# A change to a kernel

A Trainium2 kernel in raw Bass. Each change is traced through the code before it is run; then its result is given, and at the end why.

## The inputs

From the reference program:

~~~python
D_MODEL = 2048
BATCH = 1
SEQ = 256
DEPTH = 1
HEAD_DIM = 128
N_MIX_HEADS = D_MODEL // HEAD_DIM
NSA_HEADS = N_MIX_HEADS // 2
NSA_KV_GROUPS = 2
NSA_HPG = NSA_HEADS // NSA_KV_GROUPS
NSA_CMP_STRIDE = 16
NSA_CMP_LEN = 2 * NSA_CMP_STRIDE
NSA_SEL_BLOCK = 64
NSA_TOPN = 16
NSA_WINDOW = 512
NSA_FORCE_BONUS = 1.0e4
MOBA_HEADS = N_MIX_HEADS - NSA_HEADS
MOBA_BLOCK = 256
MOBA_TOPK = 3
Q_BLK = 64
MEM_LEN = 256
XA_HEADS = 4
XA_DIM = 128
PEER_HEADS = 8
PEER_NKEYS = 128
PEER_NEXPERTS = PEER_NKEYS * PEER_NKEYS
PEER_QDIM = 256
PEER_TOPK = 16
PEER_TOK_BLK = 128
DN_ALPHA = (2 * DEPTH) ** 0.25
DN_BETA = (8 * DEPTH) ** -0.25
LN_EPS = 1e-5
NSA_Q_COLS = NSA_HEADS * HEAD_DIM
NSA_KV_COLS = NSA_KV_GROUPS * HEAD_DIM
NSA_GATE_COLS = NSA_HEADS * 3
MOBA_COLS = MOBA_HEADS * HEAD_DIM
IN_SPLITS = [NSA_Q_COLS] + [NSA_KV_COLS] * 6 + [NSA_GATE_COLS] + [MOBA_COLS] * 3
IN_COLS = sum(IN_SPLITS)
kernel_name = 'nsa_moba_peer_deepnorm_hybrid'
def setup_inputs(seed: int = 0) -> dict:
    key = jax.random.key(seed)
    ks = jax.random.split(key, 24)
    nrm = lambda k, shape, s: jax.random.normal(k, shape, jnp.float32) * s
    L = DEPTH
    return {
        'x': nrm(ks[0], (BATCH, SEQ, D_MODEL), 1.0),
        'mem': nrm(ks[1], (BATCH, MEM_LEN, D_MODEL), 1.0),
        'w_in': nrm(ks[2], (L, D_MODEL, IN_COLS), D_MODEL ** -0.5),
        'cmp_pe_k': nrm(ks[3], (L, NSA_CMP_LEN, HEAD_DIM), 0.1),
        'cmp_w1_k': nrm(ks[4], (L, NSA_CMP_LEN, HEAD_DIM, HEAD_DIM), (NSA_CMP_LEN * HEAD_DIM) ** -0.5),
        'cmp_w2_k': nrm(ks[5], (L, HEAD_DIM, HEAD_DIM), HEAD_DIM ** -0.5),
        'cmp_pe_v': nrm(ks[6], (L, NSA_CMP_LEN, HEAD_DIM), 0.1),
        'cmp_w1_v': nrm(ks[7], (L, NSA_CMP_LEN, HEAD_DIM, HEAD_DIM), (NSA_CMP_LEN * HEAD_DIM) ** -0.5),
        'cmp_w2_v': nrm(ks[8], (L, HEAD_DIM, HEAD_DIM), HEAD_DIM ** -0.5),
        'w_out': nrm(ks[9], (L, NSA_Q_COLS + MOBA_COLS, D_MODEL), DN_BETA * (NSA_Q_COLS + MOBA_COLS) ** -0.5),
        'ln1_g': 1.0 + nrm(ks[10], (L, D_MODEL), 0.01),
        'ln1_b': nrm(ks[11], (L, D_MODEL), 0.01),
        'xa_wq': nrm(ks[12], (L, D_MODEL, XA_HEADS * XA_DIM), D_MODEL ** -0.5),
        'xa_wkv': nrm(ks[13], (L, D_MODEL, 2 * XA_HEADS * XA_DIM), D_MODEL ** -0.5),
        'xa_wo': nrm(ks[14], (L, XA_HEADS * XA_DIM, D_MODEL), DN_BETA * (XA_HEADS * XA_DIM) ** -0.5),
        'ln2_g': 1.0 + nrm(ks[15], (L, D_MODEL), 0.01),
        'ln2_b': nrm(ks[16], (L, D_MODEL), 0.01),
        'peer_wq': nrm(ks[17], (L, D_MODEL, PEER_HEADS * PEER_QDIM), D_MODEL ** -0.5),
        'peer_subkeys': nrm(ks[18], (L, PEER_HEADS, 2, PEER_NKEYS, PEER_QDIM // 2), (PEER_QDIM // 2) ** -0.5),
        'peer_u': nrm(ks[19], (L, PEER_NEXPERTS, D_MODEL), D_MODEL ** -0.5),
        'peer_v': nrm(ks[20], (L, PEER_NEXPERTS, D_MODEL), DN_BETA),
        'ln3_g': 1.0 + nrm(ks[21], (L, D_MODEL), 0.01),
        'ln3_b': nrm(ks[22], (L, D_MODEL), 0.01),
    }
def setup_inputs(seed=0):
    import zlib
    import numpy as np
    out = dict(_drawn_inputs(seed))
    spreads = {}
    factors = {'cmp_pe_k': 7.832, 'ln3_g': 5.529, 'ln3_b': 5.651}
    for name, (base, spread) in spreads.items():
        noise = np.random.default_rng([zlib.crc32(name.encode()), seed]).standard_normal(out[name].shape)
        drawn = base * np.exp(spread * noise) if base else spread * noise
        out[name] = __import__('jax').numpy.asarray(drawn.astype(out[name].dtype))
    for name, factor in factors.items():
        out[name] = (out[name] * factor).astype(out[name].dtype)
    return out
~~~

## The kernel

This version passes the check below. Parts that the changes do not touch are left out, as marked.

~~~python
from contextlib import ExitStack
import concourse.bass as bass
from concourse import mybir
F32 = mybir.dt.float32
F32R = mybir.dt.float32r
U32 = mybir.dt.uint32
ALU = mybir.AluOpType
ACT = mybir.ActivationFunctionType
AX_X = mybir.AxisListType.X
P = 128
T = 256
TT = T // P
D = 2048
KO = D // P
NQ = D // 512
HD = 128
NSA_H, MOBA_H, GROUPS = 8, 8, 2
CMP_STRIDE, CMP_LEN = 16, 32
N_CMP = T // CMP_STRIDE - 1
XA_H = 4
PEER_H, NKEYS, TOPK = 8, 128, 16
SCALE = float(HD) ** -0.5
ALPHA = 2.0 ** 0.25
EPS = 1e-5
MASKED = -1.0e30
TAKEN = -3.0e38
SLOPES = [2.0 ** (-(i + 1) / 2.0) for i in range(16)]
S_KC = 0
S_W1K = 8
S_NQ = 10
S_W1V = 18
S_GATE = 20
S_V = 21
S_MQK = 33
S_WOUT = 49
S_XK = 65
S_XV = 69
S_XQ = 73
S_XO = 77
S_PQ = 81
EARLY_G = 3
S_U0 = 97
S_V0 = S_U0 + 8 * EARLY_G
S_PEER = S_V0 + 8 * EARLY_G
GROUPS_P = 16
LATE_G = GROUPS_P - EARLY_G
PER_G = 16
N_SLOTS = S_PEER + LATE_G * PER_G
R = 4
AHEAD = R - 1
N_NQ, N_GATE, N_MQK, N_XK, N_XQ, N_PQ, N_U = 8, 16, 17, 33, 37, 41, 57
B_KS, B_KW, B_NQ, B_MQ = 0, 2, 4, 12
A_X = 4
A_MIX = A_X + 4
A_MEM = A_MIX + 4
A_H1 = A_MEM + 8
A_XO = A_H1 + XA_H
A_H2 = A_XO + 8
UNITS = 24
QUAD = 4
STAGE_T = 16
SQ = STAGE_T // QUAD
N_STAGE = T // STAGE_T
LAPS = 2
LAP_Q = T // QUAD // LAPS
LAP_S = LAP_Q // SQ
class Steps:
    def __init__(self, eng, sem):
        self.eng, self.sem, self.n = eng, sem, 0
    def done(self, ins):
        ins.then_inc(self.sem, 1)
        self.n += 1
    def settle(self):
        self.eng.wait_ge(self.sem, self.n)
def build(nc, a):
    with ExitStack() as ctx:
        def sb(name, shape, dt=F32, c=ctx):
            return c.enter_context(nc.sbuf_tensor(name, shape, dt))
        def sem(name):
            return ctx.enter_context(nc.semaphore(name))
        bank = [ctx.enter_context(nc.psum_tensor(f"bank{i}", [P, 512], F32)) for i in range(8)]
# ... lines 82 to 92 left out
        with ExitStack() as c0:
            CW = T + 16
# ... lines 95 to 137 left out
        with ExitStack() as c2:
            early = sb("early", [P, 8 * EARLY_G, T], c=c2)
            with ExitStack() as c3:
                idxT = sb("idxT", [P, 3, T], c=c3)
                iota_row = sb("iota_row", [P, P], c=c3)
                with ExitStack() as c4:
                    pq = sb("pq", [P, 16, T], c=c4)
                    sc = sb("sc", [P, 16, P], c=c4)
                    sv = sb("sv", [P, 16, TOPK], c=c4)
                    si = sb("si", [P, 16, TOPK], U32, c4)
                    sif = sb("sif", [P, 16, TOPK], F32, c4)
                    tv = sb("tv", [P, PEER_H, TOPK], c=c4)
                    tj = sb("tj", [P, PEER_H, TOPK], U32, c4)
                    tji = sb("tji", [P, 2, PEER_H, TOPK], U32, c4)
                    tjf = sb("tjf", [P, 2, PEER_H, TOPK], F32, c4)
                    pick = sb("pick", [P, TT, 3, PEER_H, TOPK], c=c4)
                    gsum = sb("gsum", [P, PEER_H], c=c4)
                with ExitStack() as c4:
                    oh1 = sb("oh1", [P, 2, QUAD, P], c=c4)
                    oh2 = sb("oh2", [P, 2, QUAD, P], c=c4)
                    stage = sb("stage", [P, 2, P, STAGE_T], c=c4)
            with ExitStack() as c3:
                w_hi = sb("w_hi", [P, 8, T], F32R, c3)
                w_lo = sb("w_lo", [P, 8, T], F32R, c3)
                gbuf = sb("gbuf", [P, 2, N_STAGE, 4, STAGE_T], F32, c3)
                ga = sb("ga", [P, 2, T], c=c3)
                wt = sb("wt", [P, 2, T], c=c3)
        with ExitStack() as c2:
            subk_gap = sb("subk_gap", [P, 16, T], c=c2)
            subk = sb("subk", [P, 16, P], c=c2)
        with ExitStack() as c2:
            gb3 = sb("gb3", [P, 2, D], c=c2)
        cand = pq[:, 0:8, :].rearrange("p h (i j) -> p h i j", i=TOPK)
        hot = pq[:, 8:16, :].rearrange("p h (i j) -> p h i j", i=TOPK)
        landed = [sem(f"landed{r}") for r in range(R)]
        hi_ready = sem("hi_ready")
        lo_ready = sem("lo_ready")
        slots_done = sem("slots_done")
        tb_out = sem("tb_out")
# ... lines 177 to 228 left out
        xp_ready = sem("xp_ready")
        xt_done = sem("xt_done")
        xt_out = sem("xt_out")
        xo_done = sem("xo_done")
        key_psum = sem("key_psum")
        key_out = sem("key_out")
        tv_ready = sem("tv_ready")
        te_done = sem("te_done")
        pick_ready = sem("pick_ready")
        idx_psum = sem("idx_psum")
        idx_out = sem("idx_out")
        oh1_ready = sem("oh1_ready")
        oh2_ready = sem("oh2_ready")
# ... lines 242 to 249 left out
        gdram = nc.dram_tensor("gate_matrix", (P, N_STAGE, P, STAGE_T), F32, kind="Internal").ap()
        block = ctx.enter_context(nc.Block())
        @block.sync
        def _(sp):
# ... lines 254 to 258 left out
            with sp.Fori(0, rounds) as i:
                for r in range(R):
                    sp.wait_ge(lo_ready, i * R + (r + 1))
                    sp.dma_start(ring_raw[:, r, :], a["stream"][i * R + (R + r)]).then_inc(landed[r], 16)
            for s in range(R + rounds * R, N_SLOTS):
                sp.wait_ge(lo_ready, s - R + 1)
                sp.dma_start(ring_raw[:, s % R, :], a["stream"][s]).then_inc(landed[s % R], 16)
            for j in range(NQ):
# ... lines 267 to 271 left out
        def _(pool):
# ... lines 273 to 309 left out
            pool.dma_start(subk[:], a["subkT"]).then_inc(subk_landed, 16)
            pool.iota(iota_row[:], [[1, P]], base=0, channel_multiplier=0, allow_small_or_imprecise_dtypes=True).then_inc(consts, 1)
            pool.wait_ge(lo_ready, S_U0 + AHEAD)
            with pool.Fori(0, 2 * EARLY_G) as i:
                for k in range(4):
                    s = S_U0 + AHEAD + k
                    pool.wait_ge(hi_ready, i * 4 + (s + 1))
                    pool.tensor_tensor(ring_lo[:, s % R, :], ring_raw[:, s % R, :], ring_hi[:, s % R, :].bitcast(F32),
                                       ALU.subtract).then_inc(lo_ready, 1)
            for b in range(2):
                pool.wait_ge(stage_out[b], 16 * (N_STAGE // 2))
            def load_gates(first_key, b):
                pool.dma_start(gbuf[:, b], gdram[:, :, bass.ds(first_key, 4), :]).then_inc(g_landed[b], 16)
# ... lines 323 to 329 left out
                pool.dma_start(gb3[:, j, :], a[name].partition_broadcast(P)).then_inc(gb_landed, 16)
        @block.tensor
        def _(pe):
            PASSES = ((0, 0), (0, 1), (1, 0))
            ring = (ring_hi, ring_lo)
            act = (actT_hi, actT_lo)
            def block_slot(s, n, lap=None, fresh=None):
                pe.wait_ge(lo_ready, s + 1 if lap is None else lap + (s + 1))
                for k in range(KO):
                    if fresh and k % 4 == 0:
                        pe.wait_ge(act_lo, fresh[k // 4])
                    for i, (w, x) in enumerate(PASSES):
                        last = pe.matmul(bank[n % 2][:, 0:T], ring[w][:, s % R, k * P:(k + 1) * P], act[x][:, k, :],
                                         start=(k == 0 and i == 0), stop=(k == KO - 1 and i == 2))
                last.then_inc(slots_done, 1)
            def row_slot(s, q, nq, outs, fresh=None):
                r = s % R
                pe.wait_ge(lo_ready, s + 1)
                if fresh:
                    pe.wait_ge(act_lo, fresh)
                for t in range(TT):
                    for j in range(4):
                        k = 4 * q + j
                        for n, (x, w) in enumerate(PASSES):
                            last = pe.matmul(outs[t][:, :], act[x][:, k, t * P:(t + 1) * P],
                                             ring[w][:, r, j * 512:(j + 1) * 512],
                                             start=(q == 0 and j == 0 and n == 0),
                                             stop=(q == nq - 1 and j == 3 and n == 2))
                last.then_inc(slots_done, 1)
            def pair(m):
                return bank[2 + 2 * (m % 2)], bank[3 + 2 * (m % 2)]
            for n in range(8):
                if n >= 2:
                    pe.wait_ge(tb_out, n - 1)
                block_slot(S_KC + n, n, fresh=(1, 2, 3, 4) if n == 0 else None)
            def compress(kv):
                out = bank[6 + kv]
                pe.wait_ge(blocks_lo, kv + 1)
                for half in range(2):
                    s = (S_W1K, S_W1V)[kv] + half
                    pe.wait_ge(lo_ready, s + 1)
                    for j in range(16):
                        l = 16 * half + j
# ... lines 373 to 420 left out
            def scores(u):
                qb, kb, _, _ = units[u]
                out = bank[4 + u % 2]
                pe.matmul(out[:, 0:P], qkT[:, qb, 0:P], qkT[:, kb, 0:P], start=True, stop=True)
                pe.matmul(out[:, P:384], qkT[:, qb, P:T], qkT[:, kb, :], start=True, stop=True).then_inc(s_ready, 1)
            def turn(u):
                pe.wait_ge(p_ready, 2 * (u + 1))
                if u >= 2:
                    pe.wait_ge(pt_out, u - 1)
                for i in range(3):
                    last = pe.transpose(bank[6 + u % 2][:, i * P:(i + 1) * P], z[:, u % 2, i * P:(i + 1) * P], ident[:])
                last.then_inc(pt_done, 1)
# ... lines 433 to 448 left out
            def moba_blocks(upto):
                nonlocal done
                while done < min(upto, 2 * MOBA_H):
                    pe.wait_ge(tb_out, N_MQK + done - 1)
                    block_slot(S_MQK + done, N_MQK + done)
                    done += 1
# ... lines 455 to 480 left out
            def turn_residual(kq, banks, ready):
                pe.wait_ge(ln_ready, ready)
                for t in range(TT):
                    for i in range(4):
                        k = 4 * kq + i
                        last = pe.transpose(bank[banks[t]][:, i * P:(i + 1) * P], hres[:, t, k * P:(k + 1) * P], ident[:])
                    last.then_inc(ht_done, 1)
# ... lines 488 to 529 left out
            for b in range(16):
                pe.wait_ge(tb_out, N_PQ + b - 1)
                block_slot(S_PQ + b, N_PQ + b, fresh=[A_XO + 2 * (q + 1) for q in range(4)] if b == 0 else None)
            pe.wait_ge(tb_out, N_U)
            pe.wait_ge(dve_nb, 16)
            pe.wait_ge(subk_landed, 16)
            for t in (1, 0):
                for b in range(16):
                    last = pe.matmul(bank[4 * (1 - t) + b // 4][:, (b % 4) * P:(b % 4 + 1) * P], pq[:, b, t * P:(t + 1) * P],
                                     subk[:, b, :], start=True, stop=True)
                last.then_inc(key_psum, 1)
            pe.wait_ge(key_out, 4)
            with pe.Fori(0, 4) as i:
                for k in range(4):
                    pe.wait_ge(tb_out, i * 4 + (N_U + k - 1))
                    block_slot(S_U0 + k, N_U + k, lap=i * 4)
            for t in range(TT):
                pe.wait_ge(pick_ready, t + 1)
                for c in range(3):
                    last = pe.transpose(bank[2 + t][:, c * P:(c + 1) * P], pick[:, t, c].rearrange("p h k -> p (h k)"), ident[:])
                last.then_inc(idx_psum, 1)
            pe.sem_inc(g_mm, 2)
            with pe.Fori(0, LAPS) as i:
                for q in range(LAP_Q):
                    n = i * LAP_Q + q
                    pe.wait_ge(oh1_ready, n + 1)
                    pe.wait_ge(oh2_ready, n + 1)
                    pe.wait_ge(g_out, n + 1)
                    for j in range(QUAD):
                        last = pe.matmul(bank[4 + q % 4][:, j * P:(j + 1) * P], oh2[:, q % 2, j, :], oh1[:, q % 2, j, :],
                                         start=True, stop=True)
                    last.then_inc(g_mm, 1)
                    if q % 8 == 7:
                        k = q // 8
                        pe.wait_ge(tb_out, i * 4 + (N_U + 16 + k - 1))
                        block_slot(S_U0 + 16 + k, N_U + 16 + k, lap=i * 4)
            w_part = (w_hi, w_lo)
            def weigh_experts(g, s, lap, chunk0, m0):
                for j in range(NQ):
                    outs = pair(j)
                    pe.wait_ge(dve_nb, g * 8 + (m0 + 2 * (j - 1)))
                    for half in range(2):
                        s0 = s + 2 * j + half
                        pe.wait_ge(lo_ready, g * lap + (s0 + 1))
                        for c4 in range(4):
                            c = 4 * half + c4
                            if j == 0:
                                pe.wait_ge(w_ready, g * 8 + (chunk0 + c + 1))
                            for t in range(TT):
                                for n, (x, w) in enumerate(PASSES):
                                    last = pe.matmul(outs[t][:, :], w_part[x][:, c, t * P:(t + 1) * P],
                                                     ring[w][:, s0 % R, c4 * 512:(c4 + 1) * 512],
                                                     start=(c == 0 and n == 0), stop=(c == 7 and n == 2))
                        last.then_inc(slots_done, 1)
            with pe.Fori(0, EARLY_G) as g:
                weigh_experts(g, S_V0, 8, 0, 16)
            with pe.Fori(0, LATE_G) as g:
                for c in range(8):
                    pe.wait_ge(tb_out, g * 8 + (N_U + 8 * EARLY_G + c - 1))
                    block_slot(S_PEER + c, N_U + c, lap=g * PER_G)
                weigh_experts(g, S_PEER + 8, PER_G, 8 * EARLY_G, 16 + 8 * EARLY_G)
        @block.scalar
        def _(act):
            st = Steps(act, act_step)
            def high(s, lap=None):
                r, laps = s % R, 16 * (s // R + 1)
                act.wait_ge(landed[r], laps if lap is None else lap * (16 // R) + laps)
                if lap is not None:
                    act.wait_ge(slots_done, lap + (s - AHEAD))
                elif s >= R:
                    act.wait_ge(slots_done, s - AHEAD)
                act.copy(ring_hi[:, r, :], ring_raw[:, r, :]).then_inc(hi_ready, 1)
            def deviation(n):
                act.wait_ge(var_ready, n)
                act.activation(rstd[:], rstd[:], ACT.Sqrt).then_inc(rstd_ready, 1)
            def rows_out(s, m, dst):
                act.wait_ge(slots_done, s + 1)
                for t in range(TT):
                    act.copy(dst(t), bank[2 + 2 * (m % 2) + t][:, :]).then_inc(act_nb, 1)
            def block_out(s, n, dst, scale=None, lap=None):
                act.wait_ge(slots_done, s + 1 if lap is None else lap + (s + 1))
                if scale is None:
                    ins = act.copy(dst, bank[n % 2][:, 0:T])
                else:
                    ins = act.mul(dst, bank[n % 2][:, 0:T], scale)
                ins.then_inc(tb_out, 1)
# ... lines 616 to 626 left out
            def blocks_high(kv):
                act.wait_ge(blocks_ready, kv + 1)
                act.copy(blocks_hl[:, :, 0, :], blocks[:]).then_inc(blocks_hi, 1)
            def hidden(kv):
                act.wait_ge(slots_done, (S_W1K, S_W1V)[kv] + 2)
                act.copy(hpart[:, kv, :], bank[6 + kv][:, 32:64]).then_inc(hid_part, 1)
                act.wait_ge(hid_sum, kv + 1)
                act.activation(hidT[:, kv, :], hpart[:, kv, :], ACT.Gelu_apprx_tanh).then_inc(hid_ready, 1)
# ... lines 635 to 668 left out
            def exponentials(u):
                act.wait_ge(nm_ready, u + 1)
                for t, (c0, c1) in enumerate(((0, P), (P, 384))):
                    act.activation(z[:, u % 2, c0:c1], z[:, u % 2, c0:c1], ACT.Exp, bias=nm[:, u % 2, t:t + 1],
                                   accum_out=rs[:, u % 2, t:t + 1]).then_inc(e_done, 1)
            def turned_out(u):
                act.wait_ge(pt_done, u + 1)
                if u >= 2:
                    act.wait_ge(pv_done, u - 1)
                act.copy(pT[:, u % 2, :], bank[6 + u % 2][:, 0:384]).then_inc(pt_out, 1)
            def out_of_bank(u):
                h, i, kind = units[u][2], u // 3, u % 3
                if kind:
                    act.wait_ge(pv_done, u + 1)
                    act.copy(heads[:, h, :], bank[3 if kind == 2 else 2][:, 0:T]).then_inc(head_out, 1)
            done = 0
            def moba_blocks(upto):
                nonlocal done
                while done < min(upto, 2 * MOBA_H):
                    high(S_MQK + done + AHEAD)
                    block_out(S_MQK + done, N_MQK + done, qkT[:, B_MQ + done, :], SCALE if done % 2 == 0 else None)
                    done += 1
            moba_blocks(1)
            for u in range(UNITS + 2):
                if u < UNITS:
                    exponentials(u)
                    moba_blocks(3 + (2 * u + 2) // 3)
                if 1 <= u <= UNITS:
                    turned_out(u - 1)
                if u >= 2:
                    out_of_bank(u - 2)
            act.wait_ge(slots_done, S_WOUT)
            for k in range(4):
                q = slice(4 * k, 4 * k + 4)
                act.wait_ge(head_out, 16)
                act.copy(actT_hi[:, q, :], heads[:, q, :]).then_inc(act_hi, 1)
            for s in range(S_WOUT, S_XK):
                high(s + AHEAD)
                if s >= S_XK - 4:
                    k = s - (S_XK - 4)
                    q = slice(4 * k, 4 * k + 4)
                    act.wait_ge(mem_landed, 16)
                    act.wait_ge(slots_done, s + 1)
                    act.copy(actT_hi[:, q, :], mem_raw[:, q, :]).then_inc(act_hi, 1)
            high(S_XK + AHEAD)
# ... lines 714 to 718 left out
            def residual_high(kq, first):
                for t in range(TT):
                    act.wait_ge(ht_done, first + 2 * kq + t + 1)
                    act.copy(actT_hi[:, 4 * kq:4 * kq + 4, t * P:(t + 1) * P],
                             bank[HT_BANKS[kq % 2][t]][:].rearrange("p (k t) -> p k t", k=4)).then_inc(act_hi, 1)
            for q in range(4):
                high(S_XV + q + AHEAD)
                act.wait_ge(slots_done, S_XV + q + 1)
                residual_high(q, 0)
            rows_out(S_XV + 3, 7, lambda t: xv[:, t, :])
# ... lines 729 to 745 left out
            deviation(2)
            act.wait_ge(slots_done, S_PQ)
            for q in range(4):
                residual_high(q, 8)
# ... lines 750 to 753 left out
            for i in range(4):
                act.copy(sc[:, 4 * i:4 * i + 4, :].rearrange("p b k -> p (b k)"), bank[i][:, :]).then_inc(key_out, 1)
            def early_activation(s, n, e, lap):
                high(s + AHEAD, lap)
                act.wait_ge(slots_done, lap + (s + 1))
                act.activation(early[:, e, :], bank[n % 2][:, 0:T], ACT.Gelu_apprx_tanh).then_inc(tb_out, 1)
            with act.Fori(0, 4) as i:
                for k in range(4):
                    early_activation(S_U0 + k, N_U + k, i * 4 + k, i * 4)
            for t in range(TT):
                act.wait_ge(tv_ready, t + 1)
                act.activation(pick[:, t, 2], tv[:], ACT.Exp).then_inc(te_done, 1)
            for t in range(TT):
                act.wait_ge(idx_psum, t + 1)
                act.copy(idxT[:, :, t * P:(t + 1) * P], bank[2 + t][:, 0:384].rearrange("p (c t) -> p c t", c=3)).then_inc(idx_out, 1)
            act.sem_inc(g_out, 4)
            for i in range(LAPS):
                for q in range(LAP_Q):
# ... lines 772 to 777 left out
                    act.copy(stage[:, b, :, q4 * QUAD:(q4 + 1) * QUAD],
                             bank[4 + q % 4][:].rearrange("p (t k) -> p k t", t=QUAD)).then_inc(g_out, 1)
                    if q4 == SQ - 1:
                        act.wait_ge(g_out, n + 5)
                        act.dma_start(gdram[:, sn], stage[:, b]).then_inc(stage_out[b], 16)
                    if q % 8 == 7:
                        k = 16 + 4 * i + q // 8
                        early_activation(S_U0 + k, N_U + k, k, 0)
            with act.Fori(0, EARLY_G) as g:
                for j in range(8):
                    high(S_V0 + j + AHEAD, g * 8)
            def experts(g, last):
                for j in range(PER_G):
                    s0 = S_PEER + j
                    if not (last and j + AHEAD >= PER_G):
                        high(s0 + AHEAD, g * PER_G)
                    if j < 8:
                        act.wait_ge(slots_done, g * PER_G + (s0 + 1))
                        act.wait_ge(w_mul, g * 8 + (8 * EARLY_G + j - 1))
                        act.activation(ga[:, j % 2, :], bank[(N_U + j) % 2][:, 0:T], ACT.Gelu_apprx_tanh).then_inc(tb_out, 1)
            with act.Fori(0, LATE_G - 1) as g:
                experts(g, False)
# ... lines 800 to 802 left out
        def _(dve):
            st = Steps(dve, dve_step)
            def low(s, lap=None):
                r = s % R
                dve.wait_ge(hi_ready, s + 1 if lap is None else lap + (s + 1))
                dve.tensor_tensor(ring_lo[:, r, :], ring_raw[:, r, :], ring_hi[:, r, :].bitcast(F32),
                                  ALU.subtract).then_inc(lo_ready, 1)
            def part(ap, src):
                return dve.tensor_tensor(ap[1], src, ap[0].bitcast(F32), ALU.subtract)
# ... lines 812 to 821 left out
            def blocks_sum(kv):
                dve.wait_ge(const_landed, 32)
                for g in range(GROUPS):
                    src = cmpT[:, 2 * kv + g, 0:CW]
                    windows = bass.AP(src.tensor, src.offset, [src.ap[0], [1, CMP_LEN], [CMP_STRIDE, 16]])
                    ins = dve.tensor_tensor(blocks[:, :, 16 * g:16 * g + 16], windows,
                                            pe_raw[:, kv, :].unsqueeze(2).broadcast_to([P, CMP_LEN, 16]), ALU.add)
                    st.done(ins)
                st.settle()
                dve.sem_inc(blocks_ready, 1)
            def blocks_low(kv):
                dve.wait_ge(blocks_hi, kv + 1)
                part((blocks_hl[:, :, 0, :], blocks_hl[:, :, 1, :]), blocks[:]).then_inc(blocks_lo, 1)
            def hidden_sum(kv):
                dve.wait_ge(hid_part, kv + 1)
                dve.tensor_tensor(hpart[:, kv, :], hpart[:, kv, :], bank[6 + kv][:, 0:32], ALU.add).then_inc(hid_sum, 1)
# ... lines 838 to 896 left out
            def biased(u):
                h = units[u][2]
                slope = SLOPES[2 * h] if h < NSA_H else SLOPES[2 * (h - NSA_H) + 1]
                dve.wait_ge(s_ready, u + 1)
                if u >= 2:
                    dve.wait_ge(pt_done, u - 1)
                dve.scalar_tensor_tensor(out=z[:, u % 2, :], in0=dist[:], scalar=slope, in1=bank[4 + u % 2][:, 0:384],
                                         op0=ALU.mult, op1=ALU.add).then_inc(z_done, 1)
                dve.wait_ge(z_done, u + 1)
                for t, (c0, c1) in enumerate(((0, P), (P, 384))):
                    ins = dve.tensor_reduce(nm[:, u % 2, t:t + 1], z[:, u % 2, c0:c1], AX_X, ALU.max, negate=True)
                ins.then_inc(nm_ready, 1)
            def normed(u):
                h = units[u][2]
                dve.wait_ge(e_done, 2 * (u + 1))
                if u >= 2:
                    dve.wait_ge(p_ready, 2 * (u - 1))
                ins = dve.reciprocal(rr[:, u % 2, :], rs[:, u % 2, :])
                if h < NSA_H:
                    st.done(ins)
                    st.settle()
                    ins = dve.tensor_tensor(rr[:, u % 2, :], rr[:, u % 2, :], gates[:, :, h, 1 + u % 3], ALU.mult)
                ins.then_inc(r_ready, 1)
            done = 0
            def moba_blocks(upto):
                nonlocal done
                while done < min(upto, 2 * MOBA_H):
                    low(S_MQK + done + AHEAD)
                    done += 1
# ... lines 926 to 932 left out
            def add_rows(s, bank0, j, scale, nb, stat):
                for t in range(TT):
                    h = hres[:, t, j * 512:(j + 1) * 512]
                    dve.scalar_tensor_tensor(out=h, in0=h, scalar=scale, in1=bank[bank0 + t][:, :], op0=ALU.mult,
                                             op1=ALU.add).then_inc(dve_nb, 1)
                if stat:
                    dve.wait_ge(dve_nb, nb)
                    for t in range(TT):
                        st.done(dve.bn_stats(stats[:, t, j, :], hres[:, t, j * 512:(j + 1) * 512]))
# ... lines 942 to 970 left out
            def residual_low(kq, hi_first):
                for t in range(TT):
                    dve.wait_ge(act_hi, hi_first + 2 * kq + t + 1)
                    sl = (slice(None), slice(4 * kq, 4 * kq + 4), slice(t * P, (t + 1) * P))
                    part((actT_hi[sl], actT_lo[sl]),
                         bank[HT_BANKS[kq % 2][t]][:].rearrange("p (k t) -> p k t", k=4)).then_inc(act_lo, 1)
# ... lines 977 to 1014 left out
            for j in range(NQ):
                s = S_XO + j
                low(s + AHEAD)
                dve.wait_ge(slots_done, s + 1)
                add_rows(s, 2 + 2 * (j % 2), j, ALPHA, 8 + 2 * (j + 1), True)
            norm(gb, 2)
# ... lines 1021 to 1024 left out
            def best16(n, values, top, index):
                for b in range(n):
                    st.done(dve.max(top(b, 0), values(b)))
                st.settle()
                for b in range(n):
                    st.done(dve.max_index(index(b, 0), top(b, 0), values(b)))
                for b in range(n):
                    st.done(dve.match_replace(values(b), top(b, 0), values(b), TAKEN))
                st.settle()
                for b in range(n):
                    st.done(dve.max(top(b, 1), values(b)))
                st.settle()
                for b in range(n):
                    st.done(dve.max_index(index(b, 1), top(b, 1), values(b)))
                st.settle()
            for t in range(TT):
                dve.wait_ge(key_psum, 2)
                dve.wait_ge(key_out, 4)
                if t:
                    dve.wait_ge(te_done, t)
                best16(16, lambda b: sc[:, b, :] if t else bank[4 + b // 4][:, (b % 4) * P:(b % 4 + 1) * P],
                       lambda b, i: sv[:, b, 8 * i:8 * i + 8], lambda b, i: si[:, b, 8 * i:8 * i + 8])
                st.done(dve.tensor_copy(sif[:], si[:]))
                halves = sv[:].rearrange("p (h c) k -> p h c k", c=2)
                for h in range(PEER_H):
                    st.done(dve.tensor_tensor(cand[:, h], halves[:, h, 0, :].unsqueeze(2).broadcast_to([P, TOPK, TOPK]),
                                              halves[:, h, 1, :].unsqueeze(1).broadcast_to([P, TOPK, TOPK]), ALU.add))
                st.settle()
                pairs = lambda h: cand[:, h].rearrange("p i j -> p (i j)")
                best16(PEER_H, pairs,
                       lambda h, i: tv[:, h, 8 * i:8 * i + 8], lambda h, i: tj[:, h, 8 * i:8 * i + 8])
                st.done(dve.tensor_copy(gsum[:], tv[:, :, 0]))
                st.done(dve.tensor_scalar(tji[:, 0], tj[:], 4, None, ALU.logical_shift_right))
                st.done(dve.tensor_scalar(tji[:, 1], tj[:], TOPK - 1, None, ALU.bitwise_and))
                st.settle()
                st.done(dve.tensor_copy(tjf[:], tji[:]))
                spread = lambda ap: ap.unsqueeze(2).broadcast_to([P, PEER_H, TOPK])
                dve.tensor_tensor(tv[:], tv[:], spread(gsum[:]), ALU.subtract).then_inc(tv_ready, 1)
                st.settle()
                indices = sif[:].rearrange("p (h c) k -> p h c k", c=2)
                count = iota_row[:, 0:TOPK].unsqueeze(1).broadcast_to([P, TOPK, TOPK])
                dve.wait_ge(consts, NSA_H + 1)
                for c in range(2):
                    for h in range(PEER_H):
                        st.done(dve.tensor_tensor(hot[:, h], tjf[:, c, h, :].unsqueeze(2).broadcast_to([P, TOPK, TOPK]),
                                                  count, ALU.is_equal))
                    st.settle()
                    for h in range(PEER_H):
                        st.done(dve.tensor_tensor(hot[:, h], hot[:, h],
                                                  indices[:, h, c, :].unsqueeze(1).broadcast_to([P, TOPK, TOPK]), ALU.mult))
                    st.settle()
                    st.done(dve.tensor_reduce(pick[:, t, c].rearrange("p h k -> p (h k)"),
                                              hot.rearrange("p h i j -> p (h i) j"), AX_X, ALU.add))
                    st.settle()
                dve.wait_ge(te_done, t + 1)
                st.done(dve.tensor_reduce(gsum[:], pick[:, t, 2], AX_X, ALU.add))
                st.settle()
                st.done(dve.reciprocal(gsum[:], gsum[:]))
                st.settle()
                dve.tensor_tensor(pick[:, t, 2], pick[:, t, 2], spread(gsum[:]), ALU.mult).then_inc(pick_ready, 1)
            dve.wait_ge(ht_done, 16)
            for t in range(TT):
                st.done(dve.tensor_scalar(hres[:, t, :], hres[:, t, :], ALPHA, None, ALU.mult))
            dve.wait_ge(idx_out, 2)
            with dve.Fori(0, LAPS) as i:
                for q in range(LAP_Q):
# ... lines 1091 to 1097 left out
                    dve.tensor_tensor(oh2[:, q % 2], iota_row[:].unsqueeze(1).broadcast_to([P, QUAD, P]),
                                      idxT[:, 1, bass.ds(n * QUAD, QUAD)].unsqueeze(2).broadcast_to([P, QUAD, P]),
                                      ALU.is_equal).then_inc(oh2_ready, 1)
            st.settle()
            for b in range(2):
                dve.wait_ge(stage_out[b], 16 * (N_STAGE // 2))
            def gated(src, g, c, chunk0):
                if c % 4 == 0:
                    dve.wait_ge(g_landed[c // 4], g * 16 + (16 + 2 * chunk0))
                staged = lambda ap: ap.rearrange("p (s t) -> p s t", s=N_STAGE)
                dve.tensor_tensor(staged(wt[:, c % 2, :]), staged(src), gbuf[:, c // 4, :, c % 4, :], ALU.mult).then_inc(w_mul, 1)
                dve.wait_ge(w_mul, g * 8 + (chunk0 + c + 1))
                dve.tensor_copy(w_hi[:, c, :], wt[:, c % 2, :]).then_inc(w_high, 1)
                dve.wait_ge(w_high, g * 8 + (chunk0 + c + 1))
                part((w_hi[:, c, :], w_lo[:, c, :]), wt[:, c % 2, :]).then_inc(w_ready, 1)
            def add_experts(g, s, lap, j, nb0, stat=False):
                dve.wait_ge(slots_done, g * lap + (s + 1))
                dve.wait_ge(dve_nb, g * 8 + (nb0 + 2 * j - 6))
                add_rows(s, 2 + 2 * (j % 2), j, 1.0, nb0 + 8 * g + 2 * (j + 1) if stat else None, stat)
# ... lines 1117 to 1134 left out
            def experts(g, last):
                for j in range(PER_G):
                    s0 = S_PEER + j
                    if not (last and j + AHEAD >= PER_G):
                        low(s0 + AHEAD, g * PER_G)
                    if j < 8:
                        dve.wait_ge(tb_out, g * 8 + (N_U + 8 * EARLY_G + j + 1))
                        gated(ga[:, j % 2, :], g, j, 8 * EARLY_G)
                    elif j % 2:
                        add_experts(g, s0, PER_G, (j - 8) // 2, 16 + 8 * EARLY_G, last)
# ... lines 1145 to 1148 left out
HT_BANKS = ((6, 7), (2, 3))
def causal_units():
    units = []
    for h in range(NSA_H):
        g = h // (NSA_H // GROUPS)
        units.append((B_NQ + h, B_KS + g, h, g * HD))
        units.append((B_NQ + h, B_KW + g, h, 256 + g * HD))
        units.append((B_MQ + 2 * h, B_MQ + 2 * h + 1, NSA_H + h, 512 + h * HD))
    return units
# ... lines 1158 to 1160 left out
    def columns(w):
        n = w.shape[1] // P
        return w.reshape(KO, P, n, P).transpose(2, 1, 0, 3).reshape(n, P, KO * P)
    def rows(w):
        q, n = w.shape[0] // 512, w.shape[1] // 512
        return w.reshape(q, 4, P, n, 512).transpose(3, 0, 2, 1, 4).reshape(n * q, P, 2048)
# ... lines 1167 to 1203 left out
def kernel(**inputs):
    import concourse.bacc as bacc
    from concourse.bass_utils import run_bass_kernel_spmd
    nc = bacc.Bacc("TRN2", target_bir_lowering=False, num_devices=1)
    arrays = lay_out(inputs)
    aps = {n: nc.dram_tensor(f"in_{n}", v.shape, F32, kind="ExternalInput").ap() for n, v in arrays.items()}
    aps["out"] = nc.dram_tensor("out", (T, D), F32, kind="ExternalOutput").ap()
    build(nc, aps)
    r = run_bass_kernel_spmd(nc, [{f"in_{n}": v for n, v in arrays.items()}], core_ids=[0])
    return r.results[0]["out"].reshape(1, T, D)
~~~

## The check

Each version is built for the chip and then run in the instruction-level simulator with its race detector on. The run must end, and the outputs must be finite and agree with the reference within bounds. A version can fail by a data race, a semaphore race, a deadlock, NaN or inf, wrong values, a read of memory that it has not written, or a refusal by the build. The simulator fills memory that was never written with NaN and refuses most reads of bytes that still belong to an earlier tile.

## Change 1, to the kernel above

~~~diff
--- before.py
+++ after.py
@@ -38,7 +38,7 @@
 S_XQ = 73
 S_XO = 77
 S_PQ = 81
-EARLY_G = 3
+EARLY_G = 4
 S_U0 = 97
 S_V0 = S_U0 + 8 * EARLY_G
 S_PEER = S_V0 + 8 * EARLY_G
@@ -63,7 +63,7 @@
 N_STAGE = T // STAGE_T
 LAPS = 2
 LAP_Q = T // QUAD // LAPS
-LAP_S = LAP_Q // SQ
+CHOICE_S = 8 * EARLY_G - 4 * LAPS
 class Steps:
     def __init__(self, eng, sem):
         self.eng, self.sem, self.n = eng, sem, 0
@@ -142,7 +142,6 @@
                 iota_row = sb("iota_row", [P, P], c=c3)
                 with ExitStack() as c4:
                     pq = sb("pq", [P, 16, T], c=c4)
-                    sc = sb("sc", [P, 16, P], c=c4)
                     sv = sb("sv", [P, 16, TOPK], c=c4)
                     si = sb("si", [P, 16, TOPK], U32, c4)
                     sif = sb("sif", [P, 16, TOPK], F32, c4)
@@ -163,10 +162,12 @@
                 ga = sb("ga", [P, 2, T], c=c3)
                 wt = sb("wt", [P, 2, T], c=c3)
         with ExitStack() as c2:
-            subk_gap = sb("subk_gap", [P, 16, T], c=c2)
+            before_keys = sb("before_keys", [P, 16, T], c=c2)
             subk = sb("subk", [P, 16, P], c=c2)
+            sc = sb("sc", [P, 16, P], c=c2)
         with ExitStack() as c2:
             gb3 = sb("gb3", [P, 2, D], c=c2)
+        SQUARES = [P, PEER_H, TOPK, TOPK]
         cand = pq[:, 0:8, :].rearrange("p h (i j) -> p h i j", i=TOPK)
         hot = pq[:, 8:16, :].rearrange("p h (i j) -> p h i j", i=TOPK)
         landed = [sem(f"landed{r}") for r in range(R)]
@@ -232,6 +233,7 @@
         xo_done = sem("xo_done")
         key_psum = sem("key_psum")
         key_out = sem("key_out")
+        sc_used = sem("sc_used")
         tv_ready = sem("tv_ready")
         te_done = sem("te_done")
         pick_ready = sem("pick_ready")
@@ -333,15 +335,17 @@
             PASSES = ((0, 0), (0, 1), (1, 0))
             ring = (ring_hi, ring_lo)
             act = (actT_hi, actT_lo)
-            def block_slot(s, n, lap=None, fresh=None):
-                pe.wait_ge(lo_ready, s + 1 if lap is None else lap + (s + 1))
-                for k in range(KO):
+            def block_slot(s, n, lap=None, fresh=None, tiles=(0, KO)):
+                if tiles[0] == 0:
+                    pe.wait_ge(lo_ready, s + 1 if lap is None else lap + (s + 1))
+                for k in range(*tiles):
                     if fresh and k % 4 == 0:
                         pe.wait_ge(act_lo, fresh[k // 4])
                     for i, (w, x) in enumerate(PASSES):
                         last = pe.matmul(bank[n % 2][:, 0:T], ring[w][:, s % R, k * P:(k + 1) * P], act[x][:, k, :],
                                          start=(k == 0 and i == 0), stop=(k == KO - 1 and i == 2))
-                last.then_inc(slots_done, 1)
+                if tiles[1] == KO:
+                    last.then_inc(slots_done, 1)
             def row_slot(s, q, nq, outs, fresh=None):
                 r = s % R
                 pe.wait_ge(lo_ready, s + 1)
@@ -539,7 +543,7 @@
                                      subk[:, b, :], start=True, stop=True)
                 last.then_inc(key_psum, 1)
             pe.wait_ge(key_out, 4)
-            with pe.Fori(0, 4) as i:
+            with pe.Fori(0, CHOICE_S // 4) as i:
                 for k in range(4):
                     pe.wait_ge(tb_out, i * 4 + (N_U + k - 1))
                     block_slot(S_U0 + k, N_U + k, lap=i * 4)
@@ -559,10 +563,10 @@
                         last = pe.matmul(bank[4 + q % 4][:, j * P:(j + 1) * P], oh2[:, q % 2, j, :], oh1[:, q % 2, j, :],
                                          start=True, stop=True)
                     last.then_inc(g_mm, 1)
-                    if q % 8 == 7:
-                        k = q // 8
-                        pe.wait_ge(tb_out, i * 4 + (N_U + 16 + k - 1))
-                        block_slot(S_U0 + 16 + k, N_U + 16 + k, lap=i * 4)
+                    k = CHOICE_S + q // 8
+                    if q % 8 == 0:
+                        pe.wait_ge(tb_out, i * 4 + (N_U + k - 1))
+                    block_slot(S_U0 + k, N_U + k, lap=i * 4, tiles=(2 * (q % 8), 2 * (q % 8) + 2))
             w_part = (w_hi, w_lo)
             def weigh_experts(g, s, lap, chunk0, m0):
                 for j in range(NQ):
@@ -690,13 +694,14 @@
                     done += 1
             moba_blocks(1)
             for u in range(UNITS + 2):
+                if 1 <= u <= UNITS:
+                    turned_out(u - 1)
                 if u < UNITS:
                     exponentials(u)
-                    moba_blocks(3 + (2 * u + 2) // 3)
-                if 1 <= u <= UNITS:
-                    turned_out(u - 1)
                 if u >= 2:
                     out_of_bank(u - 2)
+                if u < UNITS:
+                    moba_blocks(3 + (2 * u + 2) // 3)
             act.wait_ge(slots_done, S_WOUT)
             for k in range(4):
                 q = slice(4 * k, 4 * k + 4)
@@ -760,6 +765,10 @@
             with act.Fori(0, 4) as i:
                 for k in range(4):
                     early_activation(S_U0 + k, N_U + k, i * 4 + k, i * 4)
+            with act.Fori(4, CHOICE_S // 4) as i:
+                act.wait_ge(sc_used, 1)
+                for k in range(4):
+                    early_activation(S_U0 + k, N_U + k, i * 4 + k, i * 4)
             for t in range(TT):
                 act.wait_ge(tv_ready, t + 1)
                 act.activation(pick[:, t, 2], tv[:], ACT.Exp).then_inc(te_done, 1)
@@ -781,7 +790,7 @@
                         act.wait_ge(g_out, n + 5)
                         act.dma_start(gdram[:, sn], stage[:, b]).then_inc(stage_out[b], 16)
                     if q % 8 == 7:
-                        k = 16 + 4 * i + q // 8
+                        k = CHOICE_S + 4 * i + q // 8
                         early_activation(S_U0 + k, N_U + k, k, 0)
             with act.Fori(0, EARLY_G) as g:
                 for j in range(8):
@@ -1044,11 +1053,12 @@
                     dve.wait_ge(te_done, t)
                 best16(16, lambda b: sc[:, b, :] if t else bank[4 + b // 4][:, (b % 4) * P:(b % 4 + 1) * P],
                        lambda b, i: sv[:, b, 8 * i:8 * i + 8], lambda b, i: si[:, b, 8 * i:8 * i + 8])
+                if t:
+                    dve.sem_inc(sc_used, 1)
                 st.done(dve.tensor_copy(sif[:], si[:]))
                 halves = sv[:].rearrange("p (h c) k -> p h c k", c=2)
-                for h in range(PEER_H):
-                    st.done(dve.tensor_tensor(cand[:, h], halves[:, h, 0, :].unsqueeze(2).broadcast_to([P, TOPK, TOPK]),
-                                              halves[:, h, 1, :].unsqueeze(1).broadcast_to([P, TOPK, TOPK]), ALU.add))
+                st.done(dve.tensor_tensor(cand, halves[:, :, 0, :].unsqueeze(3).broadcast_to(SQUARES),
+                                          halves[:, :, 1, :].unsqueeze(2).broadcast_to(SQUARES), ALU.add))
                 st.settle()
                 pairs = lambda h: cand[:, h].rearrange("p i j -> p (i j)")
                 best16(PEER_H, pairs,
@@ -1062,16 +1072,12 @@
                 dve.tensor_tensor(tv[:], tv[:], spread(gsum[:]), ALU.subtract).then_inc(tv_ready, 1)
                 st.settle()
                 indices = sif[:].rearrange("p (h c) k -> p h c k", c=2)
-                count = iota_row[:, 0:TOPK].unsqueeze(1).broadcast_to([P, TOPK, TOPK])
+                count = iota_row[:, 0:TOPK].unsqueeze(1).unsqueeze(1).broadcast_to(SQUARES)
                 dve.wait_ge(consts, NSA_H + 1)
                 for c in range(2):
-                    for h in range(PEER_H):
-                        st.done(dve.tensor_tensor(hot[:, h], tjf[:, c, h, :].unsqueeze(2).broadcast_to([P, TOPK, TOPK]),
-                                                  count, ALU.is_equal))
+                    st.done(dve.tensor_tensor(hot, tjf[:, c].unsqueeze(3).broadcast_to(SQUARES), count, ALU.is_equal))
                     st.settle()
-                    for h in range(PEER_H):
-                        st.done(dve.tensor_tensor(hot[:, h], hot[:, h],
-                                                  indices[:, h, c, :].unsqueeze(1).broadcast_to([P, TOPK, TOPK]), ALU.mult))
+                    st.done(dve.tensor_tensor(hot, hot, indices[:, :, c, :].unsqueeze(2).broadcast_to(SQUARES), ALU.mult))
                     st.settle()
                     st.done(dve.tensor_reduce(pick[:, t, c].rearrange("p h k -> p (h k)"),
                                               hot.rearrange("p h i j -> p (h i) j"), AX_X, ALU.add))
~~~

### Trace

1. The diff, hunk by hunk.
 - `EARLY_G` goes from 3 to 4. `LAP_S` is removed and `CHOICE_S = 8 * EARLY_G - 4 * LAPS` is added.
 - `sc` moves from the `pq` scope to a scope after `before_keys` (the renamed `subk_gap`) and `subk`. `SQUARES` is added.
 - Semaphore `sc_used` is added.
 - `block_slot` gains `tiles`. The PE choice loop runs `CHOICE_S // 4` trips, and the lap loop spreads one block over 8 quads.
 - In ACT's attention loop, `turned_out(u - 1)` moves ahead of `exponentials(u)`, and `moba_blocks` goes last.
 - ACT gains a second `Fori(4, CHOICE_S // 4)` that waits on `sc_used`. The lap index now starts at `CHOICE_S`.
 - On DVE, `sc_used` is raised when `t` is nonzero, and per-head operations become whole-tile ones on `cand` and `hot`.

2. Constants. `CHOICE_S` = 32 - 8 = 24. `S_V0` = 97 + 32 = 129, `S_PEER` = 161, `LATE_G` = 12, and `N_SLOTS` = 161 + 192 = 353. The old values gave 145 + 208 = 353, so the stream length holds. The choice loop covers blocks 0 to 23 in six trips, and the laps cover 24 to 31. Pool's `Fori(0, 2 * EARLY_G)` makes 8 trips of 4, which is `S_U0 + 3` to `S_U0 + 34`. ACT's `high(s + AHEAD, lap)` covers the same range.

3. Space and aliasing. `early` is now 32 KiB per partition, one KiB per chunk. `before_keys` takes 16 KiB, `subk` 8 and `sc` 8. If both scopes start at the same base, `subk` lies under chunks 16 to 23 and `sc` under chunks 24 to 31. The choice scope gains 8 KiB from `early` and loses 8 KiB from `sc`, so its end is unchanged at about 60.5 KiB past the base. The weights scope ends at 32 + 8 + 8 + 8 + 2 + 2 = 60 KiB, which is below that. Earlier tenants of the moved `iota_row` and `pq` are declared in left-out lines.

4. Does writing chunks 16 to 23 overwrite `subk` while it is being read? The key matmuls precede `block_slot(S_U0 ...)` on PE, and each activation waits `slots_done` at `lap + (s + 1)`. The Trainium skill's TensorE page says that matmuls start and complete in program order, so the reads have ended by then. Chunks 24 to 31 are written only in the laps, after both `idx_psum` counts, which come after DVE's last use of `sc`. Both overlays are ordered.

5. Lap loop on PE. At i = 0, q = 0, k = 24: `tb_out` must reach N_U + 23, so activation 22 is done and bank n % 2 is free of block n - 2. Tiles are (0, 2), and the last ones, (14, 16), come at q = 7 and raise `slots_done`. ACT takes the block at its own q = 7. At q = 16, k = 26 waits for activation 24, made at ACT's q = 7, which needs only quads up to 7. At i = 1, q = 24, k = 27: the slot is `S_U0 + 31`, and its `high` comes with activation 28 at ACT's second-lap q = 7. The accumulation stays in bank 0 or 1 while the quads write banks 4 to 7, so `start` on a quad clears no bits of the open group. These counts are consistent.

6. Whole-tile DVE operands. `halves[:, :, 0, :]` is [P, 8, 16], and `unsqueeze(3)` broadcast gives [P, 8, 16, 16]. The other half with `unsqueeze(2)` gives the same shape, as does `tjf[:, c].unsqueeze(3)`. The result indexing equals the former per-head loop, with three free dimensions. `count` becomes [P, 1, 1, 16] broadcast to the same shape. `st.settle()` still follows each write. The shapes agree.

7. Attention reorder. `turned_out(u - 1)` waits `pt_done` at u, that is, `turn(u - 1)`, which needs `p_ready` for u - 1 and thus `exponentials(u - 1)`, made on the previous trip. It also waits `pv_done` for u - 3. The copy for unit u - 1 does not depend on `exponentials(u)` in the printed lines. PE's full order there is left out, so nothing is charged to this hunk.

8. The new ACT loop: can `sc_used` arrive while ACT stands at it? ACT's order after the key copies is: `Fori(0, 4)`, then `Fori(4, 6)` beginning with `act.wait_ge(sc_used, 1)`, and only then `for t in range(TT)` with `act.wait_ge(tv_ready, t + 1)` and the `Exp` that raises `te_done`.
 The only raise of `sc_used` is `dve.sem_inc(sc_used, 1)` under `if t:`, hence on DVE's second trip, after `best16` on `sc`.

9. DVE's first trip, t = 0. `key_psum` at 2 and `key_out` at 4 are met, since ACT made the four copies before its loops. `best16` reads banks 4 to 7, and `if t:` is false, so no raise. `tv_ready` goes to 1 at the subtraction. The two `c` passes then run, needing `consts` and the settled `st` counts. After them stands `dve.wait_ge(te_done, t + 1)`, which is `te_done` at 1.
 `te_done` is raised only by ACT's `act.activation(pick[:, t, 2], tv[:], ACT.Exp).then_inc(te_done, 1)`, which follows `Fori(4, 6)` in ACT's program.

10. Could the cycle be broken? ACT waits for `sc_used` 1. DVE would raise it at t = 1, but DVE cannot leave t = 0 without `te_done` 1. ACT raises that only past the `sc_used` wait. Each engine's stream is followed in order, and the wait is an instruction on ACT itself, so no later `Exp` passes it. In the original there was no ACT wait on DVE's second trip before the first `Exp`: ACT left its four trips once PE had delivered 16 blocks, and met `tv_ready` 1. The cycle here has two members and no outside supplier.

11. What else stops then? PE finishes blocks 16 and 17: block 16 needs `tb_out` N_U + 15 and block 17 needs N_U + 16, both given by activations 0 to 15. Block 18 needs N_U + 17, an activation beyond the blocked wait. PE therefore also stands, and `pick_ready` never comes. Pool stands waiting for further `hi_ready`, and SP for `lo_ready`. Nothing releases the cycle.

12. Weighing. The slot counts, overlays, lap tiling and broadcast shapes hold on the printed lines. The removed `LAP_S` could matter only in left-out lines and is not charged. The cycle between ACT's `sc_used` wait and DVE's `te_done` wait at t = 0 occurs on every schedule. The forecast is a hang during expert choice, before any output is written.

Verdict before the run: it deadlocks (chance of passing: 2 in 100).

### Result

The version deadlocked.

~~~text
DeadlockException: Deadlock detected!
simulate(): machine quiescent with 9 timeline(s) still parked — deadlock:
  Core 0: ACT waits for DVE, DVE waits for ACT.
  The program has branches, so an instruction said to be still to come may never run.
  Core 0: ACT is stuck at I-11445 (FusedRegOps, just before kernel.py:605): sc_used (Sem169) is 0 and must be >= 1. DVE I-8716 (EventSemaphore, just before kernel.py:1058) would add 1, but comes 84 instructions after I-8624, where DVE is stuck.
  Core 0: DVE is stuck at I-8624 (TensorReduce, kernel.py:1086): te_done (Sem171) is 0 and must be >= 1. ACT I-7272 (Activation, kernel.py:774) would add 1, but comes 24 instructions after I-11445, where ACT is stuck; 1 more instruction would add to it.
  Core 0: SP is stuck at I-11426 (FusedRegOps, just before kernel.py:264): lo_ready (Sem105) is 116 and must be >= 117. PL I-245 (TensorTensor, kernel.py:319) adds 1 on each pass of its loop, and PL is stuck in that loop at I-245; 64 more instructions would add to it.
  Core 0: PE is stuck at I-4810 (RegisterAlu, just before kernel.py:345): tb_out (Sem107) is 73 and must be >= 74. ACT I-7223 (Activation, kernel.py:764) would add 1, but comes 5 instructions after I-11445, where ACT is stuck; 27 more instructions would add to it.
  Core 0: PL is stuck at I-245 (TensorTensor, kernel.py:319
~~~

## Trying a fix

Steps 8 to 10 found this cycle. ACT's stuck wait wants `sc_used` (0) at 1, and DVE's wants `te_done` (0) at 1. The repair must place the first `Exp` ahead of the `sc_used` wait. Moving the second loop between the two `Exp` operations keeps both the wait and the blocks.

~~~diff
--- before.py
+++ after.py
@@ -766,9 +766,10 @@
                 for k in range(4):
                     early_activation(S_U0 + k, N_U + k, i * 4 + k, i * 4)
-            with act.Fori(4, CHOICE_S // 4) as i:
-                act.wait_ge(sc_used, 1)
-                for k in range(4):
-                    early_activation(S_U0 + k, N_U + k, i * 4 + k, i * 4)
             for t in range(TT):
+                if t:
+                    with act.Fori(4, CHOICE_S // 4) as i:
+                        act.wait_ge(sc_used, 1)
+                        for k in range(4):
+                            early_activation(S_U0 + k, N_U + k, i * 4 + k, i * 4)
                 act.wait_ge(tv_ready, t + 1)
                 act.activation(pick[:, t, 2], tv[:], ACT.Exp).then_inc(te_done, 1)
~~~

The first `Exp` needs only `tv_ready` 1 and gives DVE `te_done` 1. DVE then enters t = 1 and raises `sc_used`. ACT serves blocks 16 to 23 and meets `tv_ready` 2, so PE can reach `pick_ready`. Slot and `tb_out` totals stay unchanged. The main risk lies in what the hang hid: the moved buffers, the spread lap block and left-out counts. The printed overlays and lap waits recount correctly, so a pass is likely. Chance of passing: 85 in 100.

The patched version passed the check.

The run confirms that the cycle is gone and that the change then passes as a whole; no hunk was tested alone, nor was the patched version run on a chip. The patch cures the fault. "The repair must place the first `Exp` ahead" is too strong: dropping the wait would also break the cycle. Kept, it holds activations 16 to 23, and with them PE's blocks 18 to 23, behind `best16` on DVE's second trip, though by the order of the declarations chunks 16 to 23 lie clear of `sc`.

## Why change 1 failed

The rule is in the code and the message: a wait must not precede, in its own engine's stream, work that its raiser needs before the raise. Before the change ACT waited for nothing from DVE's second trip ahead of the first `Exp`, so the two streams could not close this cycle. A chip would hang too (not run): the Trainium skill's page on debugging hangs lists unsatisfiable semaphore waits as a cause.

The trace in hindsight. The forecast was right. Steps 8 to 10 decided it, naming the exact pair that the message prints. Step 11's count also holds.

The patched version keeps the lap tiling, the whole-tile DVE operations, the moved `sc` and the ACT reorder, so steps 3 to 7 are supported by its simulator pass; the chip is not settled by that. Step 3 put the shared base as a condition and named the left-out lines that hold earlier tenants, and step 7 left PE's unprinted order uncharged.

To carry over. When a change puts a new wait in an engine's stream, list what that engine raises after the wait, and check that the engine supplying the new semaphore needs none of it before its raise, running the supplier's loop from its first trip. Check too whether the guarded bytes are written at that point at all.
